# A change to a kernel

A Trainium2 kernel in raw Bass. Each change is traced through the code before it is run; then its result is given, and at the end why.

## The inputs

From the reference program:

~~~python
D_MODEL = 1024
BATCH = 1
SEQ = 256
DEPTH = 1
D_MIX = D_MODEL
ATTN_HEAD_DIM = 64
ATTN_HEADS = (D_MIX // 2) // ATTN_HEAD_DIM
ATTN_KV_HEADS = 2
ATTN_WIDTH = ATTN_HEADS * ATTN_HEAD_DIM
ATTN_KV_WIDTH = ATTN_KV_HEADS * ATTN_HEAD_DIM
WINDOW = 128
BLOCK = 128
ROPE_THETA = 10000.0
GLA_HEADS = 4
GLA_WIDTH = D_MIX - ATTN_WIDTH
GLA_DV = GLA_WIDTH // GLA_HEADS
GLA_DK = GLA_DV // 2
GLA_QK_WIDTH = GLA_HEADS * GLA_DK
GLA_GATE_RANK = 16
GLA_GATE_TAU = 16.0
GLA_CHUNK = 64
D_FF = 2816
PLE_DIM = 256
EPS = 1e-6
IN_SIZES = (ATTN_WIDTH, ATTN_KV_WIDTH, ATTN_KV_WIDTH,
            GLA_QK_WIDTH, GLA_QK_WIDTH, GLA_WIDTH, GLA_GATE_RANK, GLA_WIDTH)
D_IN = sum(IN_SIZES)
DEPTH_2 = 2
N_AB_LAYERS = (DEPTH_2 + 1) // 2
N_C_LAYERS = DEPTH_2 // 2
M_HEADS = 4
M_QK_DIM = 64
M_V_DIM = 128
M_CHUNK = 64
GATE_SOFTCAP = 15.0
G_HEADS = 4
G_K_DIM = 128
G_V_DIM = 128
G_CHUNK = 64
SHORT_CONV = 4
C_HEADS = 8
C_K_DIM = D_MODEL // C_HEADS
C_V_DIM = D_MODEL // C_HEADS
C_CHUNK = 32
def setup_inputs(seed=0):
    out = dict(first_inputs(seed))
    for name, value in second_inputs(seed + 1).items():
        if name != "x":
            out[name + "_2"] = value
    return out
def setup_inputs(seed=0):
    import zlib
    import numpy as np
    out = dict(_drawn_inputs(seed))
    spreads = {}
    factors = {'q_norm': 6.104,
     'k_norm': 5.215,
     'attn_sinks': 31.34,
     'ple_gate_norm': 3.801,
     'ffn_conv_b_2': 2.739}
    for name, (base, spread) in spreads.items():
        noise = np.random.default_rng([zlib.crc32(name.encode()), seed]).standard_normal(out[name].shape)
        drawn = base * np.exp(spread * noise) if base else spread * noise
        out[name] = __import__('jax').numpy.asarray(drawn.astype(out[name].dtype))
    for name, factor in factors.items():
        out[name] = (out[name] * factor).astype(out[name].dtype)
    return out
~~~

## The kernel

This version passes the check below. Parts that the changes do not touch are left out, as marked.

~~~python
from contextlib import ExitStack
import numpy as np
import concourse.bass as bass
from concourse import mybir
F32 = mybir.dt.float32
F32R = mybir.dt.float32r
U32 = mybir.dt.uint32
ALU = mybir.AluOpType
ACT = mybir.ActivationFunctionType
AX_X = mybir.AxisListType.X
P = 128
SEQ = 256
NT = SEQ // P
D = 1024
# ... lines 15 to 19 left out
BANK = 512
# ... lines 21 to 23 left out
EPS = 1e-6
# ... lines 25 to 27 left out
LEVELS = [64, 32, 16, 8, 4, 2, 1]
# ... lines 29 to 57 left out
    def did(self, engine, name):
        assert name not in self.made, name
        self.count[engine] = self.count.get(engine, 0) + 1
        self.made[name] = (f"{engine}_done", self.count[engine])
        return self.sem(f"{engine}_done"), 1
    def after(self, name):
        if self.numbered is None:
            return self.sem("pe_done"), 1
        s, n = self.numbered[name]
        return self.sem(s), n
def build(nc, A, out, numbered, stop=None):
    const_at, _ = shape_constants()
    ctx = ExitStack()
    with ctx:
        steps = Steps(nc, ctx, numbered)
        after = steps.after
        def sb(name, shape, dt=F32):
            return ctx.enter_context(nc.sbuf_tensor(name, shape, dt))
        def sem(name):
            return ctx.enter_context(nc.semaphore(name))
# ... lines 78 to 89 left out
        arena = sb("arena", [P, 13824])
        psum = ctx.enter_context(nc.psum_tensor("psum", [P, 8, BANK], F32))
# ... lines 92 to 94 left out
            def take(self, n, parts=P):
                a = self.tile[0:parts, self.n:self.n + n]
                self.n += n
                assert self.n <= self.tile.shape[1], self.n
                return a
        few = Columns(small)
        def bank(b, a=0, n=BANK):
            return psum[:, b, a:a + n]
        def cst(name, n=P):
            return const[:, const_at[name]:const_at[name] + n]
        ident = cst("ident")
# ... lines 106 to 114 left out
        lo_done = sem("lo_done")
        used = sem("used")
# ... lines 117 to 153 left out
        def gain_of(dve, name):
            n, value = gain_at[name]
            dve.wait_ge(gains_in[n % 2], value)
            return gain[:, n % 2, :]
# ... lines 158 to 160 left out
        FFN = SWIGLU + CONVFF
        first_slot, total_slots = {}, 0
# ... lines 163 to 204 left out
        def split_hi(act, p, shape=(4, 512), i=0):
            if p % 2 == 0:
                act.wait_ge(loaded[(p // 2) % RING], 32 * (p // 2 // RING + 1) + 32 * i)
            if not (isinstance(i, int) and p + 2 * RING * i < RING):
                act.wait_ge(used, p - RING + 1 + 2 * RING * i)
            r, hi, _ = piece_of(p, shape)
            nc.scalar.activation(hi, r, ACT.Copy).then_inc(hi_done, 1)
        def split_lo(dve, p, shape=(4, 512), i=0):
            dve.wait_ge(hi_done, p + 1 + 2 * RING * i)
            r, hi, lo = piece_of(p, shape)
            nc.vector.tensor_tensor(lo, r, hi.bitcast(F32), ALU.subtract).then_inc(lo_done, 1)
        def pool_split_lo(pool, p, shape=(4, 512)):
            pool.wait_ge(lo_done, p)
            pool.wait_ge(hi_done, p + 1)
            r, hi, lo = piece_of(p, shape)
            nc.gpsimd.tensor_tensor(lo, r, hi.bitcast(F32), ALU.subtract).then_inc(lo_done, 1)
# ... lines 221 to 227 left out
        def pe_turn(pe, X, t, b, to, tile, ready):
            pe.wait_ge(*after(ready))
            for c in range(4):
                last = nc.tensor.transpose(bank(to, c * P, P), tile[:, t, b * BANK + c * P:b * BANK + c * P + P], ident)
            last.then_inc(*steps.did("pe", f"{X}.T{t}{b}"))
# ... lines 233 to 235 left out
        def act_turn(act, X, t, b, at):
            src, hi, _ = turned(t, b, at)
            act.wait_ge(*after(f"{X}.T{t}{b}"))
            nc.scalar.activation(hi, src, ACT.Copy).then_inc(*steps.did("act", f"{X}.xh{t}{b}"))
        def dve_turn(dve, X, t, b, at):
            src, hi, lo = turned(t, b, at)
            dve.wait_ge(*after(f"{X}.xh{t}{b}"))
            nc.vector.tensor_tensor(lo, src, hi.bitcast(F32), ALU.subtract).then_inc(*steps.did("dve", f"{X}.xl{t}{b}"))
        half_power = few.take(64)
        def pool_rstd(pool, name, total, n, count, scratch):
            nc.gpsimd.tensor_scalar(scratch, total, 1.0 / count, EPS, ALU.mult, ALU.add)\
                .then_inc(*steps.did("pool", f"{name}.mean"))
            pool.wait_ge(*after(f"{name}.mean"))
            nc.gpsimd.tensor_tensor(scratch, scratch, half_power[:, 0:n], ALU.pow)\
                .then_inc(*steps.did("pool", name))
# ... lines 251 to 393 left out
        def pe_between(pe, X, piece=None):
# ... lines 395 to 409 left out
        def pe_piece(pe, p, hi, lo, start, i=0, tile=None):
            pe.wait_ge(lo_done, p + 1 + 2 * RING * i)
            wh, wl = weights(p, 1, D)
            for t, b in BANKS:
                if tile in (None, t):
                    tok, col = slice(t * P, t * P + P), slice(b * BANK, b * BANK + BANK)
# ... lines 416 to 418 left out
        def pe_last_pieces(pe, X, p, parts, start=False):
            for t, b in BANKS:
                tok, col = slice(t * P, t * P + P), slice(b * BANK, b * BANK + BANK)
# ... lines 422 to 431 left out
        def pe_out(pe, part, k, tile=None):
            if k == 0 and tile is None:
                wait_turned(pe, part, 0)
            pe_piece(pe, 2 * first_slot[part] + k, xh[:, k, :], xl[:, k, :], k == 0, tile=tile)
        def pe_out_last(pe, part):
            wait_turned(pe, part, 1)
            first = 6 if part == "ple" else 4
# ... lines 439 to 441 left out
        def pe_unit(pe, p, rows=(), columns=(), shape=(4, 512), which=(0, 1, 2, 3), tile=None):
# ... lines 443 to 457 left out
        def out_splits(split, eng, part, which):
            for k in which:
                split(eng, 2 * first_slot[part] + k, (2, D))
# ... lines 461 to 463 left out
        def pe_gate_up(pe, n, g, q, p, i):
            if not isinstance(g, int) or n * GROUPS + g >= 2:
                pe.wait_ge(hid_lo, g + n * GROUPS - 1)
            for k in range(4):
# ... lines 468 to 471 left out
                for kk in range(2):
                    kc = 2 * k + kk
                    for c in range(2):
                        for j in range(2):
                            col = slice(256 * j + 128 * c, 256 * j + 128 * c + 128)
# ... lines 477 to 508 left out
        def act_hidden(act, n, g, q, p, i):
            G0 = n * GROUPS
            first = isinstance(g, int) and g == 0
# ... lines 512 to 546 left out
        def act_hid_hi(act, n, g, q, p, i):
# ... lines 548 to 550 left out
            nc.scalar.activation(hidh[:, q], hp[:, q], ACT.Copy).then_inc(hid_hi, 1)
        def dve_hid_lo(dve, n, g, q):
            dve.wait_ge(hid_hi, g + n * GROUPS + 1)
            nc.vector.tensor_tensor(hidl[:, q], hp[:, q], hidh[:, q].bitcast(F32), ALU.subtract).then_inc(hid_lo, 1)
# ... lines 555 to 618 left out
        def rows(a):
# ... lines 620 to 623 left out
        def first_pieces(split, eng, st, which):
            for k in which if st in stages else ():
                if st in ("ple", "ab"):
                    first, shape = (2 * first_slot["emb"], (2, D)) if st == "ple" else (2 * first_slot["ab"], (8, 16))
# ... lines 628 to 631 left out
        def unit(w, *cols):
            wv = w.rearrange("(k p) n -> p k n", p=P)
            width = sum(b - a for a, b in cols)
            if len(cols) == 1:
                a, b = cols[0]
                return [((4, width), [(slice(2 * m, 2 * m + 2), wv[:, 4 * k + 2 * m:4 * k + 2 * m + 2, a:b])
                                      for m in range(2)]) for k in range(2)]
            (a, b), (c, d) = cols
            return [((4, width), [((ALL, ALL, slice(0, b - a)), wv[:, 4 * k:4 * k + 4, a:b]),
                                  ((ALL, ALL, slice(b - a, width)), wv[:, 4 * k:4 * k + 4, c:d])]) for k in range(2)]
        def wide(w):
            wv = w.rearrange("(k p) n -> p k n", p=P)
            return [[((2, D), [(slice(c, c + 1), wv[:, k + c:k + c + 1, :]) for c in range(2)])] for k in range(0, wv.shape[1], 2)]
        w_in, w_ple, ab_in, c_in = A["w_in"][0], A["ple_w_gate"][0], A["ab_w_in_2"][0], A["c_w_in_2"][0]
        PROJ = {
            "mix0": [unit(w_in, (AQ, AK)), unit(w_in, (AK, GK)), unit(w_in, (GK, GV), (GR, GO)),
                     unit(w_in, (GV, GR)), unit(w_in, (GO, GO + 512))],
            "mix0o": wide(A["w_out"][0]),
            "emb": wide(A["ple_w_proj"][0]),
            "ple": wide(w_ple),
            "abo": wide(A["ab_w_out_2"][0]),
            "hgo": wide(A["c_w_out_2"][0]),
            "ab": [[((8, 16), [((ALL, ALL, slice(8 * m, 8 * m + 8)), ab_in.rearrange("(k p) n -> p k n", p=P)[:, :, a:a + 8])
# ... lines 655 to 661 stand in the diff
            for slots in PROJ[part]:
                for shape, loads in slots:
                    sp_slot(sp, s, 0, shape, loads)
                    s += 1
        def piece_at(part, u):
            return 2 * (first_slot[part] + 2 * u)
        mix = nrm
# ... lines 669 to 676 left out
        a_ss, a_r = few.take(20), few.take(20)
        a_max, a_neg, a_den, a_exs = few.take(16), few.take(16), few.take(16), few.take(16)
        def pe_a_proj(pe):
            X = "mix0"
            pe_between(pe, X, lambda t, k: pe_unit(pe, piece_at(X, 0), rows=[(0, 512, [bank(0), bank(1)], (True, True))],
                                                   which=(k,), tile=t))
            pe_params(pe)
            pe_unit(pe, piece_at(X, 1), rows=[(0, 256, [bank(2, 0, 256), bank(3, 0, 256)], (True, True))],
                    columns=[(256, bank(4, 0, 256), True), (384, bank(4, 256, 256), False)])
            pe.wait_ge(*after("params"))
            pe_unit(pe, piece_at(X, 2), columns=[(0, bank(5, 0, 256), True), (128, bank(5, 256, 256), False)],
                    rows=[(256, 272, [bank(6, 0, 16), bank(6, 16, 16)], (True, False))], shape=(4, 272))
        def act_a_rows(act):
            act.wait_ge(used, piece_at("mix0", 2))
            sq = sqa.rearrange("p (t n) -> p t n", t=NT)
            nc.scalar.activation(sq[:, :, 0:512], psum[:, 0:2, :], ACT.Square).then_inc(*steps.did("act", "a.sq"))
            nc.scalar.activation(sq[:, :, 512:640], psum[:, 2:4, 0:128], ACT.Square).then_inc(*steps.did("act", "a.sk"))
            nc.scalar.activation(av, psum[:, 2:4, 128:256], ACT.Copy).then_inc(*steps.did("act", "a.v"))
        def pool_a(pool):
            pool.wait_ge(*after("a.ss"))
            pool_rstd(pool, "a.r", a_ss, 20, 64, a_r)
        def dve_a_sums(dve):
            sq = sqa.rearrange("p (t n) -> p t n", t=NT)
            ss = a_ss.rearrange("p (t k) -> p t k", t=NT)
            dve.wait_ge(*after("a.sk"))
            nc.vector.tensor_reduce(ss, sq.rearrange("p t (k d) -> p t k d", d=64), AX_X, ALU.add)\
                .then_inc(*steps.did("dve", "a.ss"))
        def dve_a_rows(dve):
# ... lines 705 to 721 left out
            for name, n, out_, heads in (("k", kn, kr, 2), ("q", qn, qr, 8)):
# ... lines 723 to 734 left out
                nc.vector.tensor_tensor(o[:, :, :, lo], o[:, :, :, lo], t_, ALU.subtract).then_inc(*steps.did("dve", f"a.{name}4"))
# ... lines 736 to 738 left out
                nc.vector.tensor_tensor(o[:, :, :, hi], o[:, :, :, hi], t_, ALU.add).then_inc(*steps.did("dve", f"a.{name}r"))
# ... lines 740 to 755 left out
        def act_a_turned(act):
            act.wait_ge(*after("a.T"))
            nc.scalar.activation(rows(qT), psum[:, 0:2, :], ACT.Copy).then_inc(*steps.did("act", "a.qT"))
# ... lines 759 to 831 left out
        def pe_a_out(pe):
            def products(t, groups):
                for k in range(8):
                    hd = (k % 4) * 2 + k // 4
# ... lines 836 to 864 left out
        ones = few.take(1)
# ... lines 866 to 932 left out
        def dve_level_l(dve, X, n, half, q, k, e, l, ready=()):
            blocks = lambda a: a.rearrange("p (m r) -> p m r", r=2 * half)
            left, right = slice(0, half), slice(half, 2 * half)
            for name in ready:
                dve.wait_ge(*after(name))
            dve.wait_ge(*after(f"{X}.e{n}"))
            nc.vector.tensor_tensor(blocks(l)[:, :, right], blocks(q)[:, :, right], blocks(e)[:, :, right], ALU.mult)\
                .then_inc(*steps.did("dve", f"{X}.l{n}r"))
            nc.vector.tensor_tensor(blocks(l)[:, :, left], blocks(k)[:, :, left], blocks(e)[:, :, left], ALU.mult)\
                .then_inc(*steps.did("dve", f"{X}.l{n}"))
        def act_level(act, X, n, e):
            act.wait_ge(*after(f"{X}.x{n}"))
            nc.scalar.activation(e, e, ACT.Exp).then_inc(*steps.did("act", f"{X}.e{n}"))
        ALL_LEVELS = [P] + LEVELS
# ... lines 947 to 1219 left out
        by_t = lambda a: a.rearrange("p (t n) -> p t n", t=NT)
        heads4 = lambda a: a.rearrange("p (t k d) -> p t k d", t=NT, d=P)
        ones_sq = ones.broadcast_to([P, P])
        def spread_heads(a, t=None):
            return a.rearrange("p (t k) -> p t k", k=4).unsqueeze(3).broadcast_to([P, a.shape[1] // 4, 4, P])
# ... lines 1225 to 1231 left out
        def pe_conv_unit(pe, name, ready=()):
# ... lines 1233 to 1257 left out
            def piece(t, k):
                if k == 0:
                    for m in range(2):
                        pe.wait_ge(lo_done, ab_p["small"] + m + 1)
                        wh, wl = weights(ab_p["small"] + m, 4, 16)
                        for kk in range(4):
                            kc = 4 * m + kk
                            tok = slice(t * P, t * P + P)
                            last = three(bank(7, t * 16, 16), xh[:, kc, tok], xl[:, kc, tok], wh[:, kk, :], wl[:, kk, :],
                                         start=(kc == 0 and t == 0), stop=(kc == KC - 1))
                        if t == 1:
                            last.then_inc(used, 1)
                pe_unit(pe, ab_p["mv"], rows=[(0, 512, [bank(0), bank(1)], (True, True))], which=(k,), tile=t)
# ... lines 1271 to 1476 left out
        def per_tile(pe, b, lhs, rhs, name):
            for t in range(NT):
                for x in range(4):
                    last = nc.tensor.matmul(bank(b + t, x * P, P), lhs(t, x), rhs(t, x), start=True, stop=True)
            last.then_inc(*steps.did("pe", name))
        tok_head = lambda a: lambda t, x: a[:, t * 512 + x * P:t * 512 + x * P + P]
        head_tok = lambda a: lambda t, x: a[:, x * 256 + t * P:x * 256 + t * P + P]
# ... lines 1484 to 1503 left out
        SOLVE = LEVELS[::-1][1:]
# ... lines 1505 to 1540 left out
        def dve_delta_level(dve, n):
            four = lambda a: a.rearrange("p (k n) -> p k n", k=4)
            mask = cst(f"level{SOLVE[n]}").unsqueeze(1).broadcast_to([P, 4, P])
            half = lambda a, t: a[:, t * 512:t * 512 + 512]
# ... lines 1545 to 1576 left out
        def dve_delta_prep(dve):
            four = lambda a: a.rearrange("p (k n) -> p k n", k=4)
# ... lines 1579 to 1584 left out
        def dve_delta_out(dve):
            four = lambda a: a.rearrange("p (k n) -> p k n", k=4)
# ... lines 1587 to 1659 left out
        def act_ab(act):
# ... lines 1661 to 1687 left out
            act.wait_ge(*after("m.ss"))
            nc.scalar.activation(dE, dE0, ACT.Copy).then_inc(*steps.did("act", "dE"))
            S("dg", (0, 1))
            act.wait_ge(used, ab_p["mo"] + 4)
            act.wait_ge(*after("dk.ss"))
            nc.scalar.activation(by_t(arena[:, 9216:10240]), psum[:, 6:8, :], ACT.Sigmoid).then_inc(*steps.did("act", "m.sig"))
            S("dg", (2,))
            for name, dst, b in (("kT2", kT2, 4), ("kbT", kbT, 6), ("qT2", qT2, 2)):
                act.wait_ge(*after(f"{name}.T"))
                nc.scalar.activation(rows(dst), psum[:, b:b + 2, :], ACT.Copy).then_inc(*steps.did("act", name))
# ... lines 1698 to 1700 left out
            act.wait_ge(used, ab_p["dg"] + 4)
            act.wait_ge(*after("dat"))
            nc.scalar.activation(by_t(gtmp), psum[:, 6:8, :], ACT.Silu).then_inc(*steps.did("act", "d.gate"))
# ... lines 1704 to 1708 left out
            nc.scalar.activation(by_t(d_sq), mix[:, :, 512:1024], ACT.Square).then_inc(*steps.did("act", "d.osq"))
# ... lines 1710 to 1713 left out
        def dve_ab(dve):
# ... lines 1715 to 1722 left out
            nc.vector.tensor_copy(gcum, bank(7, 0, 16)).then_inc(*steps.did("dve", "gate.col"))
# ... lines 1724 to 1739 left out
            dve.wait_ge(lo_done, ab_p["mo"] + 3)
# ... lines 1741 to 1747 left out
            nc.vector.tensor_tensor(heads4(kb), heads4(krow), spread_heads(gbeta), ALU.mult).then_inc(*steps.did("dve", "kb"))
# ... lines 1749 to 1757 left out
            dve.wait_ge(lo_done, ab_p["dg"] + 3)
# ... lines 1759 to 1762 left out
            for t in range(NT):
                dve_turn(dve, "abo", t, 1, 6 + t)
            dve.wait_ge(lo_done, 2 * first_slot["abo"] + 6)
            out_splits(split_lo, dve, "abo", (6, 7))
            first_pieces(split_lo, dve, "ffn2", (0, 1))
        def pool_ab(pool, gains):
            next_gain(pool, gains)
            pool_ab_masks(pool)
            pool_delta(pool)
            next_gain(pool, gains)
# ... lines 1773 to 2017 stand in the diff
            out_splits(split_hi, act, "hgo", (6, 7))
            first_pieces(split_hi, act, "ffn3", (0, 1))
        def dve_hg(dve):
            S = lambda n, which=(0, 1, 2, 3): splits(split_lo, dve, hu(n), which=which)
# ... lines 2022 to 2074 stand in the diff
        spread = {}
        SPREAD = [("q_norm", A["q_norm"][0]), ("k_norm", A["k_norm"][0]), ("gla_out_norm", A["gla_out_norm"][0]),
                  ("attn_sinks", A["attn_sinks"][0]), ("ab_m_gate_bias_2", A["ab_m_gate_bias_2"][0].rearrange("a b -> (a b)")),
                  ("ab_g_a_log_2", A["ab_g_a_log_2"][0]), ("ab_g_dt_bias_2", A["ab_g_dt_bias_2"][0])]
        for name, v in SPREAD:
            spread[name] = few.take(v.shape[0])
        gate_up = few.take(256, parts=16)
        p_rows = few.take(NT * 256).rearrange("p (t n) -> p t n", t=NT)
# ... lines 2083 to 2086 left out
        def pool_params(pool):
# ... lines 2088 to 2104 left out
            for dst, src in loads:
                pool.dma_start(dst, src).then_inc(params, 16)
# ... lines 2107 to 2133 left out
        def _(sp):
# ... lines 2135 to 2150 left out
        def _(pool):
# ... lines 2152 to 2177 left out
        def _(act):
            act_loads(act)
            for prev, st in steps_of:
                act_between(act, prev, st)
                first_pieces(split_hi, act, st, LATE.get(prev, ()))
# ... lines 2183 to 2188 left out
                if st == "ab":
                    act_ab(act)
                if st == "hg":
                    act_hg(act)
        @block.vector
# ... lines 2194 to 2199 stand in the diff
                if st and st.startswith("ffn"):
                    dve_ffn(dve, int(st[3]), following[st])
                if st == "mix0":
                    dve_mix0(dve)
                if st == "ple":
# ... lines 2205 to 2207 left out
                if st == "hg":
                    dve_hg(dve)
        @block.tensor
        def _(pe):
            pe.wait_ge(ident_in, 16)
            pe.wait_ge(*after("ones"))
# ... lines 2214 to 2225 left out
def kernel(**inputs):
# ... lines 2227 to 2232 left out
    def program(numbered):
        nc = _bacc.Bacc("TRN2", target_bir_lowering=False, num_devices=1)
        A = {name[3:]: nc.dram_tensor(name, a.shape, _mybir.dt.from_np(a.dtype), kind="ExternalInput").ap()
# ... lines 2236 to 2238 left out
    _, numbering = program(None)
    nc, _ = program(numbering)
    r = _run(nc, [arrays], core_ids=[0])
    return r.results[0]["out_0"]
~~~

## The check

Each version is built for the chip and then run in the instruction-level simulator with its race detector on. The run must end, and the outputs must be finite and agree with the reference within bounds. A version can fail by a data race, a semaphore race, a deadlock, NaN or inf, wrong values, a read of memory that it has not written, or a refusal by the build. The simulator fills memory that was never written with NaN and refuses most reads of bytes that still belong to an earlier tile.

## Change 1, to the kernel above

~~~diff
--- before.py
+++ after.py
@@ -655,7 +655,7 @@
                                for m, a in enumerate((MI, DA))])],
                    unit(ab_in, (MV, MO)), unit(ab_in, (MQ, MV)), unit(ab_in, (DK, DV)), unit(ab_in, (DQ, DK)),
                    unit(ab_in, (DV, DG)), unit(ab_in, (MO, MI)), unit(ab_in, (DG, DA))],
-            "hg": [unit(c_in, (n, n + 512)) for n in (1024, 1536, 0, 512, 2048, 2560, 3072, 3584)],
+            "hg": [unit(c_in, (n, n + 512)) for n in (1024, 0, 1536, 512, 2048, 3072, 3584, 2560)],
         }
         def sp_proj(sp, part):
             s = first_slot[part]
@@ -1773,245 +1773,253 @@
         HW = 4 * SEQ
         hq, hk, hb = ([arena[:, (3 * u + n) * HW:(3 * u + n + 1) * HW] for u in range(2)] for n in range(3))
         h_e = ((arena[:, 6144:7168], arena[:, 10752:11776]),
-               (arena[:, 6144:7168], arena[:, 2048:3072]))
+               (arena[:, 6144:7168], hb[0]))
         h_l = (arena[:, 7168:8192], arena[:, 8192:9216])
-        h_at, h_cross = arena[:, 9216:10240], arena[:, 10240:10752]
-        h_t1, h_t2 = (arena[:, 6144:7168], arena[:, 8192:9216]), (arena[:, 7168:8192], arena[:, 9216:10240])
-        h_sil = (arena[:, 10752:11776], arena[:, 1024:2048])
-        h_sq = arena[:, 0:1024]
-        lb_d, lb_e, log_lb, log_rest, lb_x = (few.take(8) for _ in range(5))
+        h_at, h_cross = (arena[:, 9216:10240], hq[0]), arena[:, 10240:10752]
+        h_sil = (arena[:, 10752:11776], hk[0])
+        h_sq = (hk[0], arena[:, 6144:7168])
+        lb_d, lb, rest = (few.take(8) for _ in range(3))
         h_ss, h_r = (few.take(8), few.take(8)), (few.take(8), few.take(8))
+        eps_col = few.take(1)
         wide2 = lambda b: psum[:, b:b + 2, :].rearrange("p b n -> p (b n)")
         hu = lambda n: piece_at("hg", n)
+        HF, HQ, HV, HG = (0, 2), (1, 3), (4, 7), (5, 6)
+        H_BANK = {0: 0, 1: 4, 2: 2, 3: 6, 4: 2, 5: 6, 6: 6, 7: 2}
+        LEVEL_BANK = (0, 4)
+        O_BANK = (2, 6)
+        LEVEL_ORDER = [8, 0, 1, 2, 3, 4, 5, 6, 7]
+        LEAD = 2
+        AFTER = [1, 1, 1, 2, 1, 2, 1, 1, 2, 1, 1, 1, 2, 1, 2, 2, 0, 0]
+        H_STEPS = [(u, n) for u in range(2) for n in LEVEL_ORDER]
+        def pieces_after(g):
+            first = LEAD + sum(AFTER[:g])
+            return [hu(2) + first + k for k in range(AFTER[g])] if g < len(AFTER) else []
+        def step_of(m):
+            return 9 * (m // 8) + 1 + m % 8
         def dve_bounds(dve):
             nc.vector.tensor_tensor(lb_d, lb_logits[:, 8:16], lb_logits[:, 0:8], ALU.subtract).then_inc(*steps.did("dve", "lb.d"))
-            dve.wait_ge(*after("lb.ln"))
-            nc.vector.scalar_tensor_tensor(log_rest, lb_d, 0.0, lb_e, ALU.max, ALU.add).then_inc(*steps.did("dve", "lb.1"))
-            nc.vector.scalar_tensor_tensor(log_lb, lb_d, 0.0, lb_e, ALU.min, ALU.subtract).then_inc(*steps.did("dve", "lb.a"))
-            dve.wait_ge(*after("lb.1"))
-            nc.vector.tensor_scalar(log_rest, log_rest, -1.0, None, ALU.mult).then_inc(*steps.did("dve", "lb.c"))
         def act_bounds(act):
             act.wait_ge(*after("lb.d"))
-            nc.scalar.activation(lb_e, lb_d, ACT.Abs).then_inc(*steps.did("act", "lb.abs"))
-            act.wait_ge(*after("lb.abs"))
-            nc.scalar.activation(lb_e, lb_e, ACT.Exp, scale=-1.0).then_inc(*steps.did("act", "lb.exp"))
-            act.wait_ge(*after("lb.exp"))
-            nc.scalar.activation(lb_e, lb_e, ACT.Ln, bias=1.0).then_inc(*steps.did("act", "lb.ln"))
-        def act_log1p_exp(act, name, a, src, ready):
-            for r in ready:
-                act.wait_ge(*after(r))
-            nc.scalar.activation(a, src, ACT.Abs).then_inc(*steps.did("act", f"{name}.abs"))
-            act.wait_ge(*after(f"{name}.abs"))
-            nc.scalar.activation(a, a, ACT.Exp, scale=-1.0).then_inc(*steps.did("act", f"{name}.exp"))
-            act.wait_ge(*after(f"{name}.exp"))
-            nc.scalar.activation(a, a, ACT.Ln, bias=1.0).then_inc(*steps.did("act", f"{name}.ln"))
+            nc.scalar.activation(lb, lb_d, ACT.Sigmoid).then_inc(*steps.did("act", "lb.s"))
+            nc.scalar.activation(rest, lb_d, ACT.Sigmoid, scale=-1.0).then_inc(*steps.did("act", "lb.rest"))
+        def dve_bounds_floor(dve):
+            dve.wait_ge(*after("lb.s"))
+            nc.vector.tensor_scalar(lb, lb, 1.0e-37, None, ALU.max).then_inc(*steps.did("dve", "lb.floor"))
         def act_h_forget(act, u):
-            act.wait_ge(used, hu(u) + 4)
-            act_log1p_exp(act, f"hf{u}", h_t1[u], wide2(2 * u), ())
-        def dve_h_forget(dve, u, between=None):
-            f = wide2(2 * u)
-            dve.wait_ge(*after(f"hf{u}.ln"))
-            nc.vector.scalar_tensor_tensor(h_t2[u], f, 0.0, h_t1[u], ALU.min, ALU.subtract).then_inc(*steps.did("dve", f"hf{u}.ls"))
-            dve.wait_ge(*after(f"hf{u}.ls"))
-            dve.wait_ge(*after("lb.c"))
-            dve.wait_ge(*after("lb.a"))
-            for x in range(4):
-                if between and x in (0, 2):
-                    between(x // 2)
-                t = slice(x * SEQ, x * SEQ + SEQ)
-                a, c = log_lb[:, 4 * u + x:4 * u + x + 1], log_rest[:, 4 * u + x:4 * u + x + 1]
-                nc.vector.tensor_scalar(hb[u][:, t], h_t2[u][:, t], c, a, ALU.add, ALU.max)
-                nc.vector.tensor_scalar(h_t1[u][:, t], h_t2[u][:, t], c, a, ALU.add, ALU.subtract)
-                last = nc.vector.scalar_tensor_tensor(hk[u][:, t], h_t2[u][:, t], c, f[:, t], ALU.add, ALU.subtract)
-            last.then_inc(*steps.did("dve", f"hf{u}.x"))
-        def act_h_decay(act, u, between=None):
-            act.wait_ge(*after(f"hf{u}.x"))
-            nc.scalar.activation(hk[u], hk[u], ACT.Exp).then_inc(*steps.did("act", f"hk{u}"))
-            if between:
-                between()
-            act_log1p_exp(act, f"hd{u}", h_t1[u], h_t1[u], ())
-        def dve_h_decay(dve, u):
-            dve.wait_ge(*after(f"hd{u}.ln"))
-            nc.vector.tensor_tensor(h_t1[u], h_t1[u], hb[u], ALU.add).then_inc(*steps.did("dve", f"hd{u}.lf"))
-            dve.wait_ge(*after(f"hd{u}.lf"))
+            act.wait_ge(used, hu(HF[u]) + 4)
+            f = wide2(H_BANK[HF[u]])
+            nc.scalar.activation(hb[u], f, ACT.Sigmoid).then_inc(*steps.did("act", f"hf{u}.s"))
+            nc.scalar.activation(hk[u], f, ACT.Sigmoid, scale=-1.0).then_inc(*steps.did("act", f"hf{u}.k"))
+            act.wait_ge(*after(f"hf{u}.s"))
+            act.wait_ge(*after("lb.floor"))
+            act.wait_ge(*after("lb.rest"))
             for x in range(4):
                 t = slice(x * SEQ, x * SEQ + SEQ)
-                last = nc.vector.tensor_tensor_scan(hb[u][:, t], ones.broadcast_to([P, SEQ]), h_t1[u][:, t], 0.0, ALU.mult, ALU.add)
-            last.then_inc(*steps.did("dve", f"hb{u}"))
+                col = slice(4 * u + x, 4 * u + x + 1)
+                nc.scalar.activation(hb[u][:, t], hb[u][:, t], ACT.Ln, scale=rest[:, col], bias=lb[:, col])\
+                    .then_inc(*steps.did("act", f"hf{u}.ln{x}"))
+        def dve_h_key(dve, u):
+            dve.wait_ge(*after(f"hf{u}.k"))
+            dve.wait_ge(*after("lb.rest"))
+            for x in range(4):
+                t = slice(x * SEQ, x * SEQ + SEQ)
+                last = nc.vector.tensor_scalar(hk[u][:, t], hk[u][:, t], rest[:, 4 * u + x:4 * u + x + 1], None, ALU.mult)
+            last.then_inc(*steps.did("dve", f"hk{u}"))
+        def dve_h_decay(dve, u, x):
+            dve.wait_ge(*after(f"hf{u}.ln{x}"))
+            t = slice(x * SEQ, x * SEQ + SEQ)
+            nc.vector.tensor_tensor_scan(hb[u][:, t], ones.broadcast_to([P, SEQ]), hb[u][:, t], 0.0, ALU.mult, ALU.add)\
+                .then_inc(*steps.did("dve", f"hb{u}{x}"))
         def act_h_q(act, u):
-            act.wait_ge(used, hu(2 + u) + 4)
-            nc.scalar.activation(hq[u], wide2(4 + 2 * u), ACT.Silu).then_inc(*steps.did("act", f"hq{u}"))
+            act.wait_ge(used, hu(HQ[u]) + 4)
+            nc.scalar.activation(hq[u], wide2(H_BANK[HQ[u]]), ACT.Silu).then_inc(*steps.did("act", f"hq{u}"))
         def act_h_v(act, u):
-            act.wait_ge(used, hu(4 + u) + 4)
+            act.wait_ge(used, hu(HV[u]) + 4)
             act.wait_ge(*after("hg.T11"))
-            nc.scalar.activation(mix[:, :, 512 * u:512 * u + 512], psum[:, 4 + 2 * u:6 + 2 * u, :], ACT.Copy, scale=float(P) ** -0.5)\
+            b = H_BANK[HV[u]]
+            nc.scalar.activation(mix[:, :, 512 * u:512 * u + 512], psum[:, b:b + 2, :], ACT.Copy, scale=float(P) ** -0.5)\
                 .then_inc(*steps.did("act", f"hv{u}"))
         def act_h_gate(act, u):
-            act.wait_ge(used, hu(6 + u) + 4)
-            act.wait_ge(*after("h0.P8" if u else "h0.l7"))
-            nc.scalar.activation(by_t(h_sil[u]), psum[:, 4:6, :], ACT.Silu).then_inc(*steps.did("act", f"hs{u}"))
-        def pe_h_columns(pe, n, b):
-            pe_unit(pe, hu(n), columns=[(c * P, bank(b + c // 2, (c % 2) * 256, 256), c % 2 == 0) for c in range(4)])
-        def pe_h_piece(pe, n, k, b):
-            pe_unit(pe, hu(n), rows=[(0, 512, [bank(b), bank(b + 1)], (True, True))], which=(k,))
-        def pe_h_level(pe, u, n):
+            act.wait_ge(used, hu(HG[u]) + 4)
+            act.wait_ge(*after("h0.l7"))
+            if u == 1:
+                act.wait_ge(*after("ho0.ss"))
+            b = H_BANK[HG[u]]
+            nc.scalar.activation(by_t(h_sil[u]), psum[:, b:b + 2, :], ACT.Silu).then_inc(*steps.did("act", f"hs{u}"))
+        H_FREE = {4: "hf1.k", 5: "hq1", 6: "hs0", 7: "ho0.read"}
+        def pe_h_piece(pe, p):
+            n, k = divmod(p - hu(0), 4)
+            b = H_BANK[n]
+            if k == 0 and n in H_FREE:
+                if n == 7:
+                    pe.wait_ge(*after("ho0.g"))
+                    pe.wait_ge(*after("ho0.sq"))
+                else:
+                    pe.wait_ge(*after(H_FREE[n]))
+            if n < 4:
+                pe_unit(pe, hu(n), columns=[(c * P, bank(b + c // 2, (c % 2) * 256, 256), c % 2 == 0) for c in range(4)], which=(k,))
+            else:
+                pe_unit(pe, hu(n), rows=[(0, 512, [bank(b), bank(b + 1)], (True, True))], which=(k,))
+        def pe_h_level(pe, g):
+            u, n = H_STEPS[g]
             X = f"h{u}"
-            if n >= 2:
-                pe.wait_ge(*after(f"{X}.put{n - 2}"))
-            elif u == 1:
-                pe.wait_ge(*after(f"h0.put{7 + n}"))
+            b = LEVEL_BANK[g % 2]
+            if g >= 2:
+                v, m = H_STEPS[g - 2]
+                pe.wait_ge(*after(f"h{v}.put{m}"))
             else:
-                pe.wait_ge(*after("hf1.x"))
+                pe.wait_ge(*after("hq0" if g else "hf0.k"))
             if n < len(ALL_LEVELS):
                 pe.wait_ge(*after(f"{X}.l{n}"))
                 l = r = h_l[n % 2]
             else:
+                pe.wait_ge(*after(f"hk{u}"))
+                pe.wait_ge(*after(f"hq{u}"))
                 l, r = hk[u], hq[u]
             if n == 0:
                 for x in range(4):
-                    last = nc.tensor.matmul(bank(0, x * P, P), head_tok(l)(0, x), head_tok(r)(1, x), start=True, stop=True)
+                    last = nc.tensor.matmul(bank(b, x * P, P), head_tok(l)(0, x), head_tok(r)(1, x), start=True, stop=True)
                 last.then_inc(*steps.did("pe", f"{X}.P{n}"))
             else:
-                per_tile(pe, 2 * (n % 2), head_tok(l), head_tok(r), f"{X}.P{n}")
-        def dve_h_put(dve, u, n):
+                per_tile(pe, b, head_tok(l), head_tok(r), f"{X}.P{n}")
+        def dve_h_put(dve, g):
+            u, n = H_STEPS[g]
             X = f"h{u}"
+            b = LEVEL_BANK[g % 2]
             dve.wait_ge(*after(f"{X}.P{n}"))
             if n == 0:
                 if u == 1:
                     dve.wait_ge(*after("h0.O"))
-                nc.vector.tensor_copy(h_cross, bank(0)).then_inc(*steps.did("dve", f"{X}.put0"))
+                nc.vector.tensor_copy(h_cross, bank(b)).then_inc(*steps.did("dve", f"{X}.put0"))
                 return
-            dve.wait_ge(*after(f"{X}.put{n - 1}" if n > 1 else f"{X}.at0"))
-            mask = cst(f"level{ALL_LEVELS[n]}") if n < len(ALL_LEVELS) else ident
-            b = 2 * (n % 2)
-            for t in range(NT):
-                four = lambda a: a.rearrange("p (m i) -> p m i", m=4)
-                last = nc.vector.copy_predicated(four(h_at[:, t * 512:t * 512 + 512]),
-                                                 mask.bitcast(U32).unsqueeze(1).broadcast_to([P, 4, P]), four(bank(b + t)))
-            last.then_inc(*steps.did("dve", f"{X}.put{n}"))
+            before = {8: f"{X}.at0", 1: f"{X}.put8"}.get(n, f"{X}.put{n - 1}")
+            dve.wait_ge(*after(before))
+            half = ALL_LEVELS[n] if n < len(ALL_LEVELS) else 0
+            if half:
+                right = lambda a: a.rearrange("p (k m r) -> p k m r", k=8, r=2 * half)[:, :, :, half:]
+                mask = cst(f"level{half}").rearrange("p (m r) -> p m r", r=2 * half)[:, :, half:]
+                mask = mask.bitcast(U32).unsqueeze(1).broadcast_to([P, 8, P // (2 * half), half])
+            else:
+                right = lambda a: a.rearrange("p (k n) -> p k n", k=8)
+                mask = ident.bitcast(U32).unsqueeze(1).broadcast_to([P, 8, P])
+            nc.vector.copy_predicated(right(h_at[u]), mask, right(wide2(b))).then_inc(*steps.did("dve", f"{X}.put{n}"))
         def dve_h_exponents(dve, m):
             u, n = divmod(m, 8)
-            ready = [f"hb{u}"] + ([f"h{(m - 2) // 8}.l{(m - 2) % 8}"] if m >= 2 else [])
+            ready = [f"hb{u}{x}" for x in range(4)] + ([f"h{(m - 2) // 8}.l{(m - 2) % 8}"] if m >= 2 else [])
             dve_level_x(dve, f"h{u}", n, ALL_LEVELS[n], hb[u], h_e[u][n % 2], ready)
-        def dve_h_levels(dve, levels, between={}):
-            for m in levels:
-                u, n = divmod(m, 8)
-                if n >= 2:
-                    dve_h_put(dve, u, n - 2)
-                    ready = [f"h{u}.P{n - 2}"]
-                else:
-                    ready = [f"h0.P{6 + n}"] if u == 1 else ["hb1"] if n == 1 else []
-                dve_level_l(dve, f"h{u}", n, ALL_LEVELS[n], hq[u], hk[u], h_e[u][n % 2], h_l[n % 2],
-                            ready + [f"hq{u}", f"hk{u}"] * (n == 0))
-                if m + 2 < 16:
-                    dve_h_exponents(dve, m + 2)
-                if m in between:
-                    between[m](dve, 0)
-                if n == 7:
-                    for last in (6, 7, 8):
-                        dve_h_put(dve, u, last)
+        def dve_h_decayed(dve, m):
+            u, n = divmod(m, 8)
+            if m >= 2:
+                v, k = divmod(m - 2, 8)
+                ready = [f"h{v}.P{k}"]
+            else:
+                ready = []
+            dve_level_l(dve, f"h{u}", n, ALL_LEVELS[n], hq[u], hk[u], h_e[u][n % 2], h_l[n % 2],
+                        ready + [f"hq{u}", f"hk{u}"] * (n == 0))
         def pe_h_out(pe, u):
             X = f"h{u}"
-            for r in (f"{X}.put8", "hv1", f"hv{u}") + (("ho0.n",) if u == 1 else ()):
+            b = O_BANK[u]
+            for r in (f"{X}.put7", f"{X}.put0", f"hv{u}") + (("hgo.xl10",) if u == 1 else ()):
                 pe.wait_ge(*after(r))
             for t in range(NT):
                 for x in range(4):
                     v = lambda s: mix[:, s, 512 * u + x * P:512 * u + x * P + P]
-                    last = nc.tensor.matmul(bank(6 + t, x * P, P), tok_head(h_at)(t, x), v(t), start=True, stop=(t == 0))
+                    last = nc.tensor.matmul(bank(b + t, x * P, P), tok_head(h_at[u])(t, x), v(t), start=True, stop=(t == 0))
                     if t == 1:
-                        last = nc.tensor.matmul(bank(7, x * P, P), h_cross[:, x * P:x * P + P], v(0), start=False, stop=True)
+                        last = nc.tensor.matmul(bank(b + 1, x * P, P), h_cross[:, x * P:x * P + P], v(0), start=False, stop=True)
             last.then_inc(*steps.did("pe", f"{X}.O"))
         def act_h_square(act, u):
             act.wait_ge(*after(f"h{u}.O"))
-            nc.scalar.activation(by_t(h_sq), psum[:, 6:8, :], ACT.Square).then_inc(*steps.did("act", f"ho{u}.sq"))
-        def pool_h(pool, u):
-            pool.wait_ge(*after(f"ho{u}.ss"))
-            pool_rstd(pool, f"ho{u}.r", h_ss[u], 8, P, h_r[u])
+            b = O_BANK[u]
+            nc.scalar.activation(by_t(h_sq[u]), psum[:, b:b + 2, :], ACT.Square).then_inc(*steps.did("act", f"ho{u}.sq"))
+        def act_h_rstd(act, u):
+            act.wait_ge(*after(f"ho{u}.ss"))
+            nc.scalar.activation(h_r[u], h_ss[u], ACT.Ln, scale=1.0 / P, bias=eps_col).then_inc(*steps.did("act", f"ho{u}.lr"))
+            act.wait_ge(*after(f"ho{u}.lr"))
+            nc.scalar.activation(h_r[u], h_r[u], ACT.Exp, scale=-0.5).then_inc(*steps.did("act", f"ho{u}.r"))
         def dve_h_sums(dve, u):
             dve.wait_ge(*after(f"ho{u}.sq"))
-            nc.vector.tensor_reduce(h_ss[u], h_sq.rearrange("p (k d) -> p k d", d=P), AX_X, ALU.add).then_inc(*steps.did("dve", f"ho{u}.ss"))
-        def dve_h_out_norm(dve, u):
-            m = mix[:, :, 512 * u:512 * u + 512]
+            nc.vector.tensor_reduce(h_ss[u], h_sq[u].rearrange("p (k d) -> p k d", d=P), AX_X, ALU.add).then_inc(*steps.did("dve", f"ho{u}.ss"))
+        def dve_h_out_gain(dve, u):
+            g = gain_of(dve, "hgh")
+            b = O_BANK[u]
+            dve.wait_ge(*after(f"h{u}.O"))
+            nc.vector.tensor_tensor(mix[:, :, 512 * u:512 * u + 512], psum[:, b:b + 2, :],
+                                    g[:, 512 * u:512 * u + 512].unsqueeze(1).broadcast_to([P, NT, 512]), ALU.mult)\
+                .then_inc(*steps.did("dve", "hg.last" if u else "ho0.g"))
+        def dve_h_out_gate(dve, u, t):
+            dve.wait_ge(*after("hg.last" if u else "ho0.g"))
             dve.wait_ge(*after(f"ho{u}.r"))
-            nc.vector.tensor_tensor(m.rearrange("p t (k d) -> p t k d", k=4), psum[:, 6:8, :].rearrange("p t (k d) -> p t k d", k=4),
-                                    spread_heads(h_r[u]), ALU.mult).then_inc(*steps.did("dve", f"ho{u}.n"))
-        def dve_h_out_gate(dve, u):
-            m = mix[:, :, 512 * u:512 * u + 512]
-            dve.wait_ge(*after(f"ho{u}.n"))
-            dve.wait_ge(*after("hg.last" if u else "hs0.g"))
-            nc.vector.tensor_tensor(m, m, by_t(h_sil[u]), ALU.mult).then_inc(*steps.did("dve", f"hgo.m{u}"))
+            dve.wait_ge(*after(f"hs{u}"))
+            for x in range(4):
+                m = mix[:, t, 512 * u + x * P:512 * u + x * P + P]
+                last = nc.vector.scalar_tensor_tensor(m, m, h_r[u][:, 4 * t + x:4 * t + x + 1], tok_head(h_sil[u])(t, x),
+                                                      ALU.mult, ALU.mult)
+            last.then_inc(*steps.did("dve", f"hgo.m{u}{t}"))
         def pe_hg(pe):
             pe_between(pe, "hg")
             wait_turned(pe, "hg", 1)
-            pe_h_columns(pe, 0, 0)
-            pe_h_columns(pe, 1, 2)
-            pe_h_columns(pe, 2, 4)
-            pe_h_columns(pe, 3, 6)
-            banks_read = {0: "hq0", 4: "hq1", 8: "hv0", 12: "hs0"}
-            def piece(k):
-                if k in banks_read:
-                    pe.wait_ge(*after(banks_read[k]))
-                pe_h_piece(pe, 4 + k // 4, k % 4, 6 if k // 4 == 1 else 4)
-            for k in range(3):
-                piece(k)
-            for m in range(18):
-                pe_h_level(pe, m // 9, m % 9)
-                if m == 9:
+            for p in range(hu(0), hu(2) + LEAD):
+                pe_h_piece(pe, p)
+            for g in range(len(H_STEPS)):
+                if g == 16:
+                    pe.wait_ge(*after("hs1"))
+                    for t in range(NT):
+                        pe_turn(pe, "hgo", t, 0, 6 + t, mix, f"hgo.m0{t}")
+                pe_h_level(pe, g)
+                if g == 9:
                     pe_h_out(pe, 0)
-                if m + 3 < 16:
-                    piece(m + 3)
-            pe.wait_ge(*after("hs1"))
-            for t in range(NT):
-                pe_turn(pe, "hgo", t, 0, 4 + t, mix, "hgo.m0")
+                for p in pieces_after(g):
+                    pe_h_piece(pe, p)
+            pe.wait_ge(*after("hv1"))
+            pe.wait_ge(*after("h1.put6"))
+            pe_out(pe, "hgo", 0)
             pe_h_out(pe, 1)
-            for k in range(4):
-                if k == 3:
-                    for t in range(NT):
-                        pe_turn(pe, "hgo", t, 1, 4 + t, mix, "hgo.m1")
+            for k in (1, 2):
                 pe_out(pe, "hgo", k)
+            for t in range(NT):
+                pe_turn(pe, "hgo", t, 1, 4 + t, mix, f"hgo.m1{t}")
+            pe_out(pe, "hgo", 3)
             pe_out_last(pe, "hgo")
         def act_hg(act):
             S = lambda n, which=(0, 1, 2, 3): splits(split_hi, act, hu(n), which=which)
             S(1, (0,))
             act_bounds(act)
             S(1, (1, 2, 3))
-            S(2, (0, 1))
+            S(2, (0,))
             act_h_forget(act, 0)
-            S(2, (2, 3))
-            S(3, (0,))
-            act_h_decay(act, 0)
-            S(3, (1,))
-            act_h_forget(act, 1)
-            S(3, (2, 3))
+            S(2, (1, 2, 3))
             act_h_q(act, 0)
-            split_hi(act, hu(4))
-            split_hi(act, hu(4) + 1)
-            split_hi(act, hu(4) + 2)
-            act_h_decay(act, 1, between=lambda: act_level(act, "h0", 0, h_e[0][0]))
-            split_hi(act, hu(4) + 3)
+            act_level(act, "h0", 0, h_e[0][0])
             act_level(act, "h0", 1, h_e[0][1])
-            for n in range(8):
-                split_hi(act, hu(5) + n)
-                if n > 1:
-                    act_level(act, "h0", n, h_e[0][n % 2])
-                if n == 0:
+            for m in range(16):
+                g = step_of(m)
+                for k in (g + 1, g + 2) if m == 7 else (g + 1,):
+                    for p in pieces_after(k):
+                        split_hi(act, p)
+                if m >= 14:
+                    out_splits(split_hi, act, "hgo", (2 * (m - 14), 2 * (m - 14) + 1))
+                if m + 2 < 16:
+                    u, n = divmod(m + 2, 8)
+                    act_level(act, f"h{u}", n, h_e[u][n % 2])
+                if m == 2:
+                    act_h_forget(act, 1)
+                if m == 5:
                     act_h_q(act, 1)
-                if n == 2:
+                if m == 7:
                     act_h_v(act, 0)
-                if n == 6:
-                    act_h_v(act, 1)
-            for n in range(8):
-                split_hi(act, hu(7) + n)
-                act_level(act, "h1", n, h_e[1][n % 2])
-                if n == 0:
+                if m == 8:
+                    act_h_square(act, 0)
+                if m == 9:
+                    act_h_rstd(act, 0)
                     act_h_gate(act, 0)
-                if n == 2:
-                    act_h_square(act, 0)
-                if n == 6:
+                if m == 13:
                     act_h_gate(act, 1)
-            for t in range(NT):
-                act_turn(act, "hgo", t, 0, 4 + t)
+            act_h_v(act, 1)
+            for t in range(NT):
+                act_turn(act, "hgo", t, 0, 6 + t)
             act_h_square(act, 1)
+            act_h_rstd(act, 1)
             out_splits(split_hi, act, "hgo", (4, 5))
             for t in range(NT):
                 act_turn(act, "hgo", t, 1, 4 + t)
@@ -2022,53 +2030,56 @@
             S(1, (0,))
             dve_bounds(dve)
             S(1, (1, 2, 3))
-            S(2, (0, 1))
-            dve_h_forget(dve, 0)
-            S(2, (2, 3))
-            S(3, (0,))
-            dve_h_decay(dve, 0)
-            S(3, (1,))
-            dve_h_forget(dve, 1, between=lambda m: S(3, (2 + m,)))
+            dve_bounds_floor(dve)
+            S(2, (0,))
+            dve_h_key(dve, 0)
+            for x in range(4):
+                dve_h_decay(dve, 0, x)
+            S(2, (1,))
             dve_h_exponents(dve, 0)
             dve_h_exponents(dve, 1)
-            dve_h_levels(dve, (0,))
-            dve_h_decay(dve, 1)
-            dve_h_levels(dve, range(1, 16), {10: dve_h_sums, 11: dve_h_out_norm, 15: dve_h_out_gate})
-            for t in range(NT):
-                dve_turn(dve, "hgo", t, 0, 4 + t)
+            S(2, (2, 3))
+            for m in range(16):
+                g = step_of(m)
+                for k in (g - 3, g - 2) if m == 8 else (g - 2,):
+                    if k >= 0:
+                        dve_h_put(dve, k)
+                dve_h_decayed(dve, m)
+                if m == 3:
+                    dve_h_key(dve, 1)
+                if 3 <= m < 7:
+                    dve_h_decay(dve, 1, m - 3)
+                if m + 2 < 16:
+                    dve_h_exponents(dve, m + 2)
+                for k in (g + 1, g + 2) if m == 7 else (g + 1,):
+                    for p in pieces_after(k):
+                        split_lo(dve, p)
+                if m == 9:
+                    dve_h_out_gain(dve, 0)
+                    dve_h_sums(dve, 0)
+                if m in (12, 13):
+                    dve_h_out_gate(dve, 0, m - 12)
+            out_splits(split_lo, dve, "hgo", (0,))
+            for t in range(NT):
+                dve_turn(dve, "hgo", t, 0, 6 + t)
+            dve_h_put(dve, 16)
+            dve_h_put(dve, 17)
+            out_splits(split_lo, dve, "hgo", (1,))
+            dve_h_out_gain(dve, 1)
             dve_h_sums(dve, 1)
-            dve.wait_ge(lo_done, 2 * first_slot["hgo"] + 2)
             out_splits(split_lo, dve, "hgo", (2, 3))
-            dve_h_out_norm(dve, 1)
-            dve_h_out_gate(dve, 1)
-            out_splits(split_lo, dve, "hgo", (4, 5))
+            dve_h_out_gate(dve, 1, 0)
+            dve_h_out_gate(dve, 1, 1)
+            out_splits(split_lo, dve, "hgo", (4,))
             for t in range(NT):
                 dve_turn(dve, "hgo", t, 1, 4 + t)
-            out_splits(split_lo, dve, "hgo", (6, 7))
+            out_splits(split_lo, dve, "hgo", (5, 6, 7))
             first_pieces(split_lo, dve, "ffn3", (0, 1))
         def pool_hg(pool, gains):
-            for n in range(2):
-                pool_split_lo(pool, hu(4) + n)
-            pool.wait_ge(*after("hf1.x"))
-            nc.gpsimd.memset(h_at, 0.0).then_inc(*steps.did("pool", "h0.at0"))
-            for n in range(2, 13):
-                pool_split_lo(pool, hu(4) + n)
-            g = gain_of(pool, "hgh")
-            def gate_gain(u):
-                a = by_t(h_sil[u])
-                pool.wait_ge(*after(f"hs{u}"))
-                nc.gpsimd.tensor_tensor(a, a, g[:, 512 * u:512 * u + 512].unsqueeze(1).broadcast_to([P, NT, 512]), ALU.mult)\
-                    .then_inc(*steps.did("pool", "hg.last" if u else "hs0.g"))
-            pool.wait_ge(*after("h0.O"))
-            nc.gpsimd.memset(h_at, 0.0).then_inc(*steps.did("pool", "h1.at0"))
-            pool_split_lo(pool, hu(4) + 13)
-            pool_split_lo(pool, hu(4) + 14)
-            pool_h(pool, 0)
-            gate_gain(0)
-            for n in range(15, 18):
-                pool_split_lo(pool, hu(4) + n)
-            gate_gain(1)
-            pool_h(pool, 1)
+            nc.gpsimd.memset(h_at[0], 0.0).then_inc(*steps.did("pool", "h0.at0"))
+            pool.wait_ge(*after("h0.l7"))
+            pool.wait_ge(*after("h0.P8"))
+            nc.gpsimd.memset(h_at[1], 0.0).then_inc(*steps.did("pool", "h1.at0"))
             next_gain(pool, gains)
         staged = arena[:, 4096:4096 + 5 * P].rearrange("p (b n) -> p b n", b=5)
         conv_m, conv_g, lb_logits, gate_bias = few.take(16), few.take(48), few.take(16), few.take(2)
@@ -2194,6 +2205,7 @@
         def _(dve):
             nc.vector.memset(zero_r[:, :].bitcast(F32), 0.0).then_inc(*steps.did("dve", "zero_r"))
             nc.vector.memset(ones, 1.0).then_inc(*steps.did("dve", "ones"))
+            nc.vector.memset(eps_col, EPS).then_inc(*steps.did("dve", "eps_col"))
             for prev, st in steps_of:
                 dve_between(dve, prev, st)
                 first_pieces(split_lo, dve, st, LATE.get(prev, ()))
~~~

### Trace

1. The diff, hunk by hunk.
 - `"hg"` loads: column order becomes 1024, 0, 1536, 512, 2048, 3072, 3584, 2560.
 - Tables: `h_e[1][1]` becomes `hb[0]`; `h_at` becomes a pair (arena 9216:10240 and `hq[0]`); `h_sq` moves; `lb`, `rest`, `eps_col` replace the log columns; bank maps and `AFTER` are added.
 - Forget gate: Sigmoid and Ln replace the log-space chain. It touches `hb`, `hk` and the f banks.
 - PE: `pe_h_piece`, `pe_h_level`, `pe_h_out` use banks 0/4 for levels and 2/6 for outputs.
 - `dve_h_put`: right-half `copy_predicated`.
 - Output: gain on DVE, rstd on ACT, gate per tile.
 - `act_hg`, `dve_hg`, `pool_hg`: new schedules; every `split_lo` moves to DVE; pool keeps two memsets.
 - A memset of `eps_col` at the start of the DVE program.

2. Do units and columns agree? Columns 1024 and 1536 (f) are units 0 and 2, as `HF = (0, 2)`. Columns 0 and 512 (q) are units 1 and 3. Column 2048 (v0) is unit 4, 2560 (v1) is unit 7, 3072 and 3584 (gates) are 5 and 6. `HQ`, `HV`, `HG` match.

3. Piece count: `sum(AFTER)` is 22 and `LEAD` is 2, so 24 pieces follow `hu(2)`: six units of four. The first PE loop issues relative pieces 0 to 9. `S(2, ...)` splits 8 to 11, which covers `pieces_after(0)` and `(1)`. The loops split `pieces_after(g+1)`: m=0 gives 2, m=7 gives 9 and 10, m=8 gives 11, m=12 gives 16-1=15, m=15 gives none. No piece is missing or repeated, and `lo_done` now has one writer in this stage, which settles the dropped `lo_done` wait.

4. PSUM reuse. f0 is in 0-1, q0 in 4-5, f1 in 2-3, q1 in 6-7.
 - Level g=0 (bank 0) waits `hf0.k`; g=1 (bank 4) waits `hq0`; later levels wait for the put two steps before.
 - v0 (2-3) waits `hf1.k`; g0 (6-7) waits `hq1`; g1 (6-7) waits `hs0`.
 - `h0.O` in 2-3 waits `hv0`; v1 in 2-3 waits `ho0.g` and `ho0.sq`. The unused string `"ho0.read"` is never looked up, because n == 7 takes the other branch.
 - The `hgo` turn into 6-7 waits `hs1`; `h1.O` in 6-7 waits `hgo.xl10`; the second turn into 4-5 follows `h1.put7`.
 - `pe_out` waits `hv1` and `h1.put6`, which frees 0 to 3. The bank line of `pe_piece` is left out.

5. Can the ring deadlock? `split_hi` waits `used >= p - RING + 1`, and `RING` is left out. At m=15 ACT splits `hgo` piece 3, and `hv1` comes only after the loop, while `pe_out(..., 0)` waits `hv1`. With RING of 3 this would hang. The old code split `hu(7) + 7`, also `hgo` piece 3, before the Exp of `h1` level 7, and PE could use `hgo` piece 0 only after `h1.put8`, hence after that level. With RING of 3 the old code would hang, so RING is at least 4, and the wait needs only relative piece 27-4=23, issued after level 15.
 Level 15 needs `h1.l5` (m=13), whose Exp ACT issued at m=11, and put 13. No cycle.

6. Middle trip, m=9 (g=11). ACT splits `pieces_after(12)`, relative 17 and 18; the second needs at most piece 14 used, which follows level 9. Then `act_h_rstd(0)` waits `ho0.ss`. DVE reaches `dve_h_sums` after put 9, `h1.l1`, and the lo splits whose hi is already issued. `ho0.sq` waits `h0.O`, which needs `h0.put7` (DVE m=8) and `hv0` (ACT m=7). `hs0` follows, then piece 16 on PE. It runs.
 Tail: DVE turns, puts 16 and 17, splits 1, gain, sums, splits 2 and 3. `h1.O` needs put17 and `hgo.xl10`, both before. ACT's pieces 4 and 5 need at most `hgo` 0 and 1 used, which have their lo. It closes.

7. Arena aliases. `h_at[1]` over `hq[0]` (0:1024): the memset waits `h0.l7` and `h0.P8`, the last readers. `h_e[1][1]` over `hb[0]`: exponents(9) runs at m=7 after a wait on `h0.l7`, and the last reader of `hb[0]` was exponents(7). `h_sil[0]` over `h_e[0][1]` waits `h0.l7`. `h_sq[0]` in `hk[0]` waits `h0.O`, after P8 and after `put7`, hence l7; `h_sil[1]` there waits `ho0.ss`. `h_sq[1]` over `h_e[1][0]` waits `h1.O`.

8. `h_at[0]` (9216:10240): `nc.gpsimd.memset(h_at[0], 0.0)` lost `pool.wait_ge(*after("hf1.x"))` and the two `pool_split_lo` waits. Within this stage nothing else touches those columns, since `h_t2` is gone. Is an earlier user still alive? `m.sig` of the `ab` stage sits there, and whatever the FFN puts in the arena is left out, as is the pool's program before `pool_hg`. This stays open and is no proven fault.

9. `eps_col`: ACT reads it after `ho{u}.ss`, a later count of `dve_done`; the memset increments the same semaphore earlier on the in-order DVE. Written first. `few` shrinks from 40 columns to 25 here.

10. Values. Old: log-space form of log(lb + rest·sigmoid(f)); new: `Ln` with scale `rest` and bias `lb`, where `lb` is sigmoid(d) and `rest` sigmoid(-d). Key: rest·sigmoid(-f), as before. The floor 1e-37 keeps Ln finite. The in-place scan reads and writes the same addresses elementwise. The rstd is exp(-0.5·ln(ss/128 + eps)), the same value as the old power. `h_r` index `4*t+x` matches the (t, head) order of `h_ss`.

11. `copy_predicated`: for half=64 the views are [P,8,1,64], for half=1 [P,8,64,1], for the identity [P,8,128]. Queries lie on the free axis and `dve_level_l` puts q in the right half, so left columns hold nothing wanted. Data come from PSUM, mask from SBUF: one PSUM input. The first put (n=8) waits `at0`; the order of levels does not matter with disjoint masks.

12. Two readers of one output bank. `act_h_square` and `dve_h_out_gain` both wait only `h{u}.O`. For u=0, DVE's lo splits of `pieces_after(12)` need hi that ACT issues at m=9, after the square at m=8, and ScalarE's queue is strict FIFO. So ACT has gone first.
 For u=1 nothing orders them: ACT Square and DVE multiply both read banks 6-7 when `h1.O` fires. The Trainium skill's PSUM page says that reads of one bank and quadrant by two engines collide on hardware, reads against reads included. Both are reads, so no byte changes under a reader; whether the race detector counts this pair is not settled by the printed lines.

13. Weighing. Deadlock, values, shapes and names close. Two points remain, both of kind B: the read pair on banks 6-7 (certain to be unordered, uncertain to be reported) and the early memset of 9216:10240 (depends on lines left out). The riskiest new write access within the stage, `h_at[1]` over `hq[0]`, closes on the waits for `h0.l7` and `h0.P8`. The forecast is a pass by a modest margin, with a race as the alternative.

Verdict before the run: it passes the check (chance of passing: 60 in 100).

### Result

The version failed with a data race.

~~~text
PsumBankConflict: PSUM bank conflict (core 0): Activation READ(psum) and the earlier DVE READ(psum) both use PSUM bank 6, partitions 0-31, and nothing orders them: the earlier instruction is DVE instruction #905 and engine Activation is only synchronized with DVE instructions through #903.
Prior Instruction I-4733 : DVE TensorTensor wait:S[pe_done]>=155 out=[dt.float32@arena_set+12288:[[13824, 128], [1024, 2], [1, 512]]] in=[dt.float32@psum_set+3072:[[4096, 128], [1, 1024]], dt.float32@gain_set+1536:[[2048, 128], [0, 2], [1, 512]]] op=AluOpType.mult  update:S[dve_done]++1
Current Instruction I-2561 : ACT Activation wait:S[pe_done]>=155 out=[dt.float32@arena_set+6144:[[13824, 128], [1, 1024]]] in=[dt.float32@psum_set+3072:[[4096, 128], [1, 1024]], 0, 1, 0] func=ActivationFunctionType.Square  update:S[act_done]++1
~~~

## Trying a fix

Step 12 found this fault. I-4733 is the `hg.last` multiply of `dve_h_out_gain`, I-2561 the `Square` of `act_h_square`; both wait only `pe_done` 155, `h1.O`. ScalarE knows VectorE through #903, not #905. The multiply must also wait for `ho{u}.sq`.

~~~diff
--- before.py
+++ after.py
@@ -1945,4 +1945,5 @@
             b = O_BANK[u]
             dve.wait_ge(*after(f"h{u}.O"))
+            dve.wait_ge(*after(f"ho{u}.sq"))
             nc.vector.tensor_tensor(mix[:, :, 512 * u:512 * u + 512], psum[:, b:b + 2, :],
                                     g[:, 512 * u:512 * u + 512].unsqueeze(1).broadcast_to([P, NT, 512]), ALU.mult)\
~~~

The square now finishes before the multiply reads banks 6 and 7, and likewise banks 2 and 3 for u=0. `dve_h_sums` already waits for the same `ho{u}.sq` right after the multiply, and the square needs nothing from that multiply, so no cycle arises. No space or semaphore count changes. The remaining risk is a later fault that this stop hid, in the tail after `h1.O` or in the output values. Chance of passing: 85 in 100.

The patched version passed the check.

The patched version passed, and it was not run on a chip. The patch cures the fault: the multiply for u = 1 starts after the Square has read banks 6 and 7. It gives up their overlap. For u = 0, step 12 had already found the order. "both wait only `pe_done` 155" is not exact: `gain_of` also puts a wait on `gains_in` before the multiply, which does not order it against this Square.

## Why change 1 failed

The Trainium skill's PSUM page decides the case: two engines may not access one bank and quadrant at once, reads against reads included. It reports `PSUM_COLLISION` (status 1004) and mostly wrong data for the colliding readers. A chip would be harmed whenever the two reads overlap; not run.

Before the change, `dve_h_out_norm` read these banks only after `ho{u}.r`, which follows `ho{u}.ss` and so the Square.

The trace in hindsight. Step 12 found the pair, the banks and the shared wait, and stated the page's rule. It then discounted the rule: "Both are reads, so no byte changes under a reader". That assumed a hazard needs a write. With the pair certain to be unordered, as step 13 says, the forecast should have been a data race.

Step 12's order for u = 0 holds: the DVE splits before the gain need `hi_done` increments that ACT issues after its Square.

Step 8's open point, `nc.gpsimd.memset(h_at[0], 0.0)` without the dropped wait, has no support in the runs. The patched version leaves it as it was and passed the check, which settles nothing about a chip.

To carry over. When a change lets two engines access the same PSUM bank and quadrant, look for waits, direct or through other instructions, that order the two accesses; on PSUM two reads conflict just as a read and a write do.
